# A change to a kernel

A Trainium2 kernel in raw Bass. Each change is traced through the code before it is run; then its result is given, and at the end why.

## The inputs

From the reference program:

~~~python
D_MODEL = 1024
BATCH = 1
SEQ = 256
DEPTH = 2
RET_WIDTH = D_MODEL // 2
RET_HEAD_DIM = 64
RET_HEADS = RET_WIDTH // RET_HEAD_DIM
DIFF_WIDTH = D_MODEL - RET_WIDTH
DIFF_HEAD_DIM = 64
DIFF_V_DIM = 2 * DIFF_HEAD_DIM
DIFF_HEADS = DIFF_WIDTH // DIFF_V_DIM
MIX_WIDTH = RET_WIDTH + DIFF_WIDTH
D_IN_PROJ = 4 * RET_WIDTH + 3 * DIFF_WIDTH
D_FF = -(-8 * D_MODEL // (3 * 256)) * 256
CHUNK = 128
Q_BLOCK = 128
EPS = 1e-6
CHUNK_2 = 64
HEAD_DIM = 64
NORM_EPS = 1e-6
A_HEADS = 4
A_W = A_HEADS * HEAD_DIM
A_LEFT_CHUNKS = 8
A_MAX_REL = 128
B_HEADS = 4
B_Q_LORA = 256
B_KV_LORA = 128
B_NOPE = 64
B_ROPE = 32
B_V = 64
ROPE_THETA = 10000.0
C_HEADS = 4
C_W = C_HEADS * HEAD_DIM
FORGET_BIAS_MEAN = 3.0
CONV_CH = 256
CONV_K = 31
N_BRANCH = 4
BRANCH_W = 256
D_FF_2 = 4 * D_MODEL
IN_SPLITS = (A_W, A_W, A_W,
             B_Q_LORA, B_KV_LORA, B_ROPE,
             C_W, C_W, C_W, C_HEADS,
             CONV_CH, CONV_CH)
IN_COLS = sum(IN_SPLITS)
_drawn_inputs = setup_inputs
def setup_inputs(seed=0):
    out = dict(first_inputs(seed))
    for name, value in second_inputs(seed + 1).items():
        if name != "x":
            out[name + "_2"] = value
    return out
def setup_inputs(seed=0):
    import zlib
    import numpy as np
    out = dict(_drawn_inputs(seed))
    spreads = {}
    factors = {'ret_norm_g': 4.038,
     'dq_norm_g': 3.789,
     'dk_norm_g': 3.652,
     'diff_norm_g': 3.439,
     'b_gate_2': 8.0,
     'rel_bias_2': 4.692,
     'g_q_lat_2': 8.0,
     'g_kv_lat_2': 7.835,
     'b_dw_2': 4.753,
     'g_conv_ln_2': 3.383,
     'b_conv_ln_2': 8.0}
    for name, (base, spread) in spreads.items():
        noise = np.random.default_rng([zlib.crc32(name.encode()), seed]).standard_normal(out[name].shape)
        drawn = base * np.exp(spread * noise) if base else spread * noise
        out[name] = __import__('jax').numpy.asarray(drawn.astype(out[name].dtype))
    for name, factor in factors.items():
        out[name] = (out[name] * factor).astype(out[name].dtype)
    return out
~~~

## The kernel

This version passes the check below. Parts that the changes do not touch are left out, as marked.

~~~python
from contextlib import ExitStack
import numpy as np
import concourse.bass as bass
from concourse import mybir
F32 = mybir.dt.float32
F32R = mybir.dt.float32r
I32 = mybir.dt.int32
ALU = mybir.AluOpType
ACT = mybir.ActivationFunctionType
AX = mybir.AxisListType
P = 128
SEQ = 256
R = SEQ // P
# ... lines 14 to 17 left out
NB = 512
RING = 4
AHEAD = 3
FILLS = (4, 2, 2)
LINE = 512
RETW, HD = 512, 64
RH = RETW // HD
DH, DVD = 4, 128
# ... lines 26 to 31 stand in the diff
    0, 256, 512, 768, 1024, 1152, 1184, 1440, 1696, 1952, 1956, 2212)
NBR, BW = 4, 256
FF2 = 4096
TAPS = 31
BQD = 96
CAD = 66
MASKED = -1e30
KTS1 = [4] * 14 + [4] * 4 + [4] * 22 + [4, 4, 4, 4, 4, 2] * 2
# ... lines 40 to 46 stand in the diff
OUT_OF = (0, 0, 1, 0)
PRODUCTS = ("G0", "U0", "U1", "G1", "B0", "G2", "B1", "G3", "B2", "G4", "B3", "G5", "B4", "G6", "B5", "B6", "G7", "B7")
KTS2 = [4] * 2 * len(COLS2)
# ... lines 50 to 52 left out
assert len(KTS2) % RING == 0
# ... lines 54 to 63 left out
def shape_constants():
# ... lines 65 to 69 left out
    ahead = t[None, :] - p[:, None]
# ... lines 71 to 76 left out
    for at, unit in ((C_MCH, 64), (C_MCA, 1)):
# ... lines 78 to 89 left out
S_X, S_XM, S_XR = 0, 4, 6
# ... lines 91 to 102 left out
class Place:
    def __init__(self, e):
        self.e, self.base, self.k = e, {}, {}
    def now(self, name):
        return self.base.get(name, 0) + self.k.get(name, 0)
    def next(self, name, n=1):
        self.k[name] = self.k.get(name, 0) + n
        return self.now(name)
    def index(self, name):
        return self.k.get(name, 0)
    def rounds(self, n, per):
        base, k = dict(self.base), dict(self.k)
        with self.e.Fori(0, n) as i:
            for name, by in per.items():
                self.base[name] = i * by + base.get(name, 0)
            yield i
            grown = {x: self.k[x] - k.get(x, 0) for x in self.k if self.k[x] != k.get(x, 0)}
            assert grown == {x: y for x, y in per.items() if y}, (self.e, grown, per)
        self.base = base
        self.k = {x: k.get(x, 0) + n * per.get(x, 0) for x in {*k, *per}}
    def layers(self, per, short=()):
        for l in range(DEPTH):
            k = dict(self.k)
            yield l
            grown = {x: self.k[x] - k.get(x, 0) for x in self.k if self.k[x] != k.get(x, 0)}
            left_out = dict(short) if l == DEPTH - 1 else {}
            due = {x: y - left_out.get(x, 0) for x, y in per.items() if y != left_out.get(x, 0)}
            assert grown == due, (self.e, grown, due)
def bcast(row, at, n):
    return bass.AP(row.tensor, at, [[0, P], [1, n]])
def build(nc, t, out):
    with ExitStack() as ctx:
        def sb(name, shape, dt=F32):
            return ctx.enter_context(nc.sbuf_tensor(name, shape, dt))
        def sem(name):
            return ctx.enter_context(nc.semaphore(name))
# ... lines 139 to 162 left out
        def over(name, shape, kb, dt=F32):
            n = 4
            for s in shape[1:]:
                n *= s
            at = int(kb * 1024)
            assert at + n <= arena_bytes, (name, at + n)
            return nc.alloc_sbuf_tensor_at(name, shape, dt, offset=base_at + at)
# ... lines 170 to 179 left out
        decay = [decay01[:, h % 6] if h % 6 < 2 else
                 proj1[:, h // 2 - 1, DQ + (h % 2) * 2 * SEQ:DQ + (h % 2 + 1) * 2 * SEQ] for h in range(RH)]
# ... lines 182 to 188 stand in the diff
        p_b = over("p_b", [P, R, 512], 8)
        term2 = over("term2", [P, R, NB], 8)
# ... lines 191 to 228 left out
        acc, turn, score = [bank[0:2], bank[2:4]], bank[4:6], bank[6:8]
# ... lines 230 to 247 left out
        acc_free = sem("acc_free")
        turned = sem("turned")
        turn_hi = sem("turn_hi")
        turn_free = sem("turn_free")
        scores = sem("scores")
# ... lines 253 to 260 left out
        squares = sem("squares")
# ... lines 262 to 264 left out
        act_done = sem("act_done")
# ... lines 266 to 275 left out
        pool_step = sem("pool_step")
        held = sem("held")
# ... lines 278 to 283 stand in the diff
        row_out = sem("row_out")
        row_added = sem("row_added")
# ... lines 286 to 292 left out
        def hold(e):
            e.sem_inc(held, 1)
        def rows_of(r):
            return slice(r * P, (r + 1) * P)
# ... lines 297 to 299 left out
        def _(sp):
# ... lines 301 to 304 left out
            def slab(*parts):
# ... lines 306 to 309 left out
                for (dst, src), landed in zip(parts, (slab_in[s], slab_rest_in[s])):
                    sp.dma_start(dst(w_raw[:, s]), src).then_inc(landed, 16)
            def rows(w, k0, n, c0, cols):
                def part(a, b):
                    src = w[(k0 + a) * P:(k0 + b) * P, bass.ds(c0, cols)]
                    return lambda s: s[:, a:b, 0:cols], src.rearrange("(c p) n -> p c n", p=P)
                if n == 1:
                    h = cols // 2
                    src = w[k0 * P:(k0 + 1) * P, :]
# ... lines 319 to 321 left out
            def halves(w, k0, c0):
                src = w[k0 * P:(k0 + 4) * P, bass.ds(c0, HALF)]
# ... lines 324 to 351 left out
            for l in q.layers(dict(slab=len(KTS2))):
# ... lines 353 to 381 left out
                for i in q.rounds(UPS // 4, dict(slab=4)):
                    for b in range(4):
                        src = w["w_up"][:, bass.ds(i * (2 * NB) + b * HALF, HALF)].rearrange("(c p) n -> p c n", p=P)
# ... lines 385 to 389 left out
            sp.wait_ge(acc_free, 2 + DEPTH * BLOCKS1 + DEPTH * BLOCKS2 - 1)
# ... lines 391 to 398 left out
        def _(pe):
            q = Place(pe)
            pe.sem_inc(slab_used, RING)
            def open_block():
                pe.wait_ge(acc_free, q.next("blk"))
                return acc[(q.index("blk") - 1) % 2]
            def read_out(blk):
                pe.wait_ge(acc_free, blk + 2)
            def slab_product(a, hi, lo, kts, cols, first, last, between=None):
                pe.wait_ge(lo_ready, q.next("slab") + RING)
                s = (q.index("slab") - 1) % RING
                for j, kt in enumerate(kts):
                    for r in range(R):
                        begin, end = first and j == 0, last and j == len(kts) - 1
# ... lines 413 to 429 left out
            def take_slab():
                pe.wait_ge(lo_ready, q.next("slab") + RING)
                return (q.index("slab") - 1) % RING
            def half_product(a, s, js, kts, first=False, last=False):
                for j, kt in zip(js, kts):
                    for r in range(R):
                        begin, end = first and j == js[0], last and j == js[1]
                        pe.matmul(a[r][:, :], hT_hi[:, kt, rows_of(r)], w_hi[:, s, j, :], start=begin, stop=False)
                        pe.matmul(a[r][:, :], hT_hi[:, kt, rows_of(r)], w_lo[:, s, j, :], start=False, stop=False)
                        mm = pe.matmul(a[r][:, :], hT_lo[:, kt, rows_of(r)], w_hi[:, s, j, :], start=False, stop=end)
                return mm
            def wide_block(cols=NB):
# ... lines 442 to 467 stand in the diff
                all_turned()
                a, last = open_block(), q.now("blk") - 1
                def turn_rest():
                    read_out(last)
                    turn_x(1)
                product(a, hT_hi, hT_lo, range(0, 4), cols, True, False, at_half(turn_rest))
                all_turned()
                product(a, hT_hi, hT_lo, range(4, 8), cols, False, True)
            def first_pair(product, by_tiles=False):
                pe.wait_ge(turn_free, q.now("turn"))
                last, turned_to, a = q.now("blk"), q.now("turn"), [open_block()]
                def turn_rest():
                    read_out(last)
                    pe.wait_ge(x_rest_in, 16)
                    turn_x(1)
# ... lines 483 to 494 left out
            def turn_pair(qsrc, ksrc):
                return turn_group([(qsrc(0), 0), (qsrc(1), P), (ksrc(0), 2 * P), (ksrc(1), 3 * P)])
            def score_bank():
                pe.wait_ge(scores_out, q.next("scores"))
                return score[(q.index("scores") - 1) % 2]
# ... lines 500 to 505 left out
            turn_group([(grows[:, :], 0)])
            fill(FILLS[1])
            pe.wait_ge(x_in, 32)
            turn_x(0)
            pe.wait_ge(lam_terms, 1)
            pe.matmul(score[0][:, 0:2 * DEPTH], ones[0:HD, :], lprod[0:HD, :], start=True, stop=True).then_inc(lam_sums, 1)
# ... lines 512 to 518 stand in the diff
                    for m in range(2):
                        b = score_bank()
                        pe.wait_ge(turn_free, group["diff", h] + 2)
# ... lines 522 to 524 left out
                        mm.then_inc(scores, 1)
                def turn_combined(h):
                    pe.wait_ge(dve_ready, q.next("dve"))
                    group["comb", h] = turn_group([(comb1[:, h % 2, r, kt * P:(kt + 1) * P], kt * SEQ + r * P)
                                                   for kt in range(R) for r in range(R)])
                def diff_values(h):
                    pe.wait_ge(turn_free, group["comb", h] + 2)
                    if h == 0:
                        read_out(projection[3])
                    pe.wait_ge(turn_free, q.next("turn"))
                    o = turn[(q.index("turn") - 1) % 2]
# ... lines 536 to 540 left out
                    mm.then_inc(turned, 1)
                def ret_scores(h):
# ... lines 543 to 548 left out
                    mm.then_inc(scores, 1)
                    item[h] = q.now("scores")
                def ret_values(j):
# ... lines 552 to 564 left out
                    mm.then_inc(turned, 1)
# ... lines 566 to 641 left out
                half_product(a[1], s[2], (0, 1), (4, 5), first=True)
# ... lines 643 to 646 left out
                pe.wait_ge(turn_free, turned_half + 2)
                half_product(a[0], s[1], (2, 3), (6, 7), last=True).then_inc(slab_used, 1)
# ... lines 649 to 677 stand in the diff
                              dict(turn=2)):
                projection = [q.now("blk") + n for n in range(len(COLS2) + 3)]
# ... lines 680 to 690 left out
                def pair_scores(h):
                    pe.wait_ge(scores_out, q.now("scores") + 2)
# ... lines 693 to 695 left out
                    for at, n, cols in ((0, 0, P), (P, 2 * P, 2 * P)):
                        at_q = slice(0, P) if n == 0 else slice(P, 2 * P)
                        for e in range(2):
# ... lines 699 to 701 left out
                            if n:
                                mm.then_inc(scores, 1)
                def head_scores(h):
                    g = h - 2
                    pe.wait_ge(scores_out, q.next("scores") + 1)
# ... lines 707 to 709 left out
                    pe.matmul(b[:, P:3 * P], s[:, P:2 * P], s[:, 2 * P:4 * P], start=True, stop=True).then_inc(scores, 1)
# ... lines 711 to 714 left out
                def pair_values(h):
                    pe.wait_ge(turn_free, group["probs", h] + 2)
                    if h == 1:
                        pe.wait_ge(scores_out, q.now("scores") + 2)
# ... lines 719 to 862 left out
                last = q.now("blk")
                first = [(open_block(), up_slab())]
# ... lines 865 to 890 left out
        def _(act):
# ... lines 892 to 896 left out
            act.activation(small[:, B_DF:B_DF + 32], small[:, B_DF:B_DF + 32], ACT.Exp).then_inc(act_done, 1)
# ... lines 898 to 900 left out
            def split_hi(kts=4):
                s = q.index("slab") % RING
                q.next("slab")
                n = q.next(f"in{s}", 16)
                act.wait_ge(slab_in[s], n)
                act.wait_ge(slab_rest_in[s], n)
                act.wait_ge(slab_used, q.now("slab"))
                act.copy(w_hi[:, s, 0:kts, :], w_raw[:, s, 0:kts, :]).then_inc(hi_ready, 1)
            def used(n):
                act.wait_ge(slab_used, q.next("used", n) + RING)
            def block_of():
                q.next("blk")
# ... lines 913 to 929 stand in the diff
                ins.then_inc(turn_hi, 1)
            def table_of(function):
                act.activation(spare[:, :], cst[:, C_ID:C_ID + 1], function)
            def square_x(b):
                for r in range(R):
                    ins = act.activation(junk[:, :], x[:, r, b * NB:(b + 1) * NB], ACT.Square,
                                         accum_out=stat[:, S_X + 2 * b + r:S_X + 2 * b + r + 1])
                    step(ins) if r == 0 else ins.then_inc(squares, 1)
                act.wait_ge(squares, q.next("squares"))
            def take_x1(gain):
                take_model((4, 5), gain)
                take_model((6, 7), gain)
                read_out(q.now("blk"))
                square_x(1)
            def added(b, gain, n=2):
                if b == 1:
                    take_model((0, 1), gain)
# ... lines 947 to 952 left out
            rstd = [stat[:, S_XR + r:S_XR + r + 1] for r in range(R)]
# ... lines 954 to 968 left out
            act.activation(lam[:, 0:4], score[0][:, 0:4], ACT.Exp).then_inc(act_done, 1)
# ... lines 970 to 972 left out
            act.copy(w_hi[:, 1, 0:2, :], w_raw[:, 1, 0:2, :]).then_inc(second_hi, 1)
            act.wait_ge(slab_rest_in[1], q.now("in1"))
            act.copy(w_hi[:, 1, 2:4, :], w_raw[:, 1, 2:4, :]).then_inc(hi_ready, 1)
            q.next("slab")
            for _ in range(AHEAD - 2):
                split_hi()
# ... lines 979 to 985 stand in the diff
            for l in q.layers(per1):
                ahead = iter(KTS1[AHEAD:] + KTS1[:AHEAD])
                def splits(n):
                    for _ in range(n):
                        split_hi(next(ahead))
                projection = [q.now("blk") + n for n in range(len(COLS1) + 1)]
                def take_proj(at, n, function=ACT.Copy):
                    used(n)
                    a = block_of()
                    act.wait_ge(acc_free, q.now("blk") + 1)
                    for r in range(R):
                        ins = act.activation(proj1[:, r, at:at + NB], a[r][:, :], function, scale=rstd[r])
                    ins.then_inc(acc_free, 1)
                def take(dst, src):
                    b = next_turn()
                    act.wait_ge(turn_free, q.now("turn") + 1)
                    act.copy(dst, src(b)).then_inc(turn_free, 1)
                def take_outputs(at):
                    take(mixed1[:, :, at:at + P], lambda b: b[:, 0:R * P].rearrange("p (r c) -> p r c", r=R))
                def take_pair(j, gain=None):
                    b = next_turn()
                    act.wait_ge(turn_free, q.now("turn") + 1)
                    if gain is None:
                        act.copy(qkT1[:, j, :], b[:, :]).then_inc(turn_free, 1)
                    else:
# ... lines 1011 to 1013 left out
                        act.copy(qkT1[:, j, SEQ:2 * SEQ], b[:, SEQ:2 * SEQ]).then_inc(turn_free, 1)
                def take_combined(h):
                    take(combT1[:, h % 2].rearrange("p r k -> p (r k)"), lambda b: b[:, :])
                def mixed_hi(kt, gain):
                    b = next_turn()
                    hold(act)
                    act.activation(hT_hi[:, kt:kt + 2, :], b[:, :].rearrange("p (c n) -> p c n", n=SEQ), ACT.Copy,
                                   scale=gcols[:, bass.ds(l + gain, 1)]).then_inc(turn_hi, 1)
                def decays(heads):
                    for h in heads:
                        act.activation(decay[h][:, 0:SEQ], cst[:, C_LOW:C_LOW + SEQ], ACT.Exp,
                                       scale=small[:, bass.ds(l * 8 + B_DB + h, 1)])
                        act.activation(decay[h][:, SEQ:2 * SEQ], cst[:, C_UP:C_UP + SEQ], ACT.Exp,
                                       scale=small[:, bass.ds(l * 8 + B_DF + h, 1)]).then_inc(decay_arg, 1)
                def exponentials(h):
                    act.wait_ge(soft_ready, q.next("soft"))
# ... lines 1030 to 1037 left out
                def square_outputs(at, cols):
                    act.wait_ge(turn_free, q.now("turn") + 2)
                    if at < NB:
                        act.sem_inc(outputs_in, 1)
                    act.activation(sqo[:, :, at % NB:at % NB + cols], mixed1[:, :, at:at + cols],
                                   ACT.Square).then_inc(squares, 1)
                    q.next("squares")
                def square_heads(n):
                    read_out(q.now("blk"))
                    act.activation(sq1[:, :, n * 512:(n + 1) * 512], proj1[:, :, (DQ, DK)[n]:(DQ, DK)[n] + 512],
                                   ACT.Square).then_inc(squares, 1)
                    q.next("squares")
                take_x1(l * 16)
                act.wait_ge(rstd_ready, q.next("rstd"))
# ... lines 1052 to 1096 left out
                act.wait_ge(scores_out, q.next("scores", 2 * DH + 2) + 2)
# ... lines 1098 to 1102 left out
                square_outputs(0, HALF)
# ... lines 1104 to 1112 left out
                square_outputs(HALF, HALF)
                mixed_hi(6, G_R)
                splits(1)
                added(0, l * 16 + 8)
# ... lines 1117 to 1141 stand in the diff
                used(6)
                block_of()
# ... lines 1144 to 1150 stand in the diff
            per2 = dict(heads=3, slab=len(KTS2), used=len(KTS2), blk=BLOCKS2, turn=TURNS2, soft=12, act_job=1,
                        rstd=4, squares=5, conv=1, hid=UPS, step=STEPS_ACT2,
                        **{f"in{s}": 16 * len(KTS2) // RING for s in range(RING)})
            for l in q.layers(per2, dict(used=8, slab=AHEAD, turn=2, **{f"in{s}": 16 for s in range(AHEAD)})):
                ahead = iter(KTS2[AHEAD:] + KTS2[:AHEAD])
                def splits(n):
                    for _ in range(n):
                        split_hi(next(ahead))
# ... lines 1159 to 1161 left out
                def take_block(dst, cols, scales, n):
                    used(n)
                    a = block_of()
                    act.wait_ge(acc_free, q.now("blk") + 1)
                    for r in range(R):
                        ins = act.activation(dst(r), a[r][:, 0:cols], ACT.Copy, scale=scales[r])
                    ins.then_inc(acc_free, 1)
# ... lines 1169 to 1171 left out
                def take_group(g):
# ... lines 1173 to 1175 left out
                    act.copy(qkT2[0:n, g % 3, :], b[0:n, :]).then_inc(turn_free, 1)
                def take_probs(h):
                    b = next_turn()
                    ordered()
                    act.copy(softT2[:, h % 2, :], b[:, 0:3 * P]).then_inc(turn_free, 1)
                def take_branch(dst):
                    act.wait_ge(heads_out, q.next("heads"))
                    act.copy(dst[:, :, :], score[1][:, :].rearrange("p (c n) -> p c n", n=SEQ)).then_inc(branch_hi, 1)
                def exponentials(h):
                    act.wait_ge(soft_ready, q.next("soft"))
# ... lines 1186 to 1191 left out
                def latents():
                    read_out(projection[4])
                    n = 0
                    for src in (p_b[:, :, QL - AV:QL - AV + 256], p_c[:, :, 0:P]):
                        for r in range(R):
# ... lines 1197 to 1199 left out
                            step(ins) if n < 4 else ins.then_inc(squares, 1)
# ... lines 1201 to 1205 left out
                    ins.then_inc(turn_hi, 1)
                    b = next_turn()
                    act.activation(lat_hi[:, 2, :], b[:, 0:SEQ], ACT.Copy,
                                   scale=ccols[:, bass.ds(l * 65 + 64, 1)]).then_inc(turn_hi, 1)
                def heads(first, end):
                    for h in range(first, end + 2):
# ... lines 1212 to 1225 left out
                        if h == end + 1 == 5:
                            act.wait_ge(act_job, q.next("act_job"))
                            step(act.activation(stat[:, S_A:S_A + 8], stat[:, S_A:S_A + 8], ACT.Exp))
                            act.activation(stat[:, S_A:S_A + 8], stat[:, S_A:S_A + 8], ACT.Ln,
                                           bias=1.0).then_inc(act_done, 1)
                            table_of(ACT.Tanh)
                        yield
                def side():
                    table_of(ACT.Exp)
                    read_out(projection[1])
                    act.activation(p_conv[:, :, 256:512], p_conv[:, :, 256:512], ACT.Tanh, scale=0.5).then_inc(act_done, 1)
# ... lines 1237 to 1274 left out
                def latent_product(n):
                    if n == 0:
                        act.wait_ge(rstd_ready, q.next("rstd"))
                    dst = (lambda r: qB[:, r].rearrange("p h d -> p (h d)"), lambda r: kvB[:, r, :])[n]
                    take_block(dst, (384, 512)[n], lat[n], 1)
                def gate(u):
                    used(2)
                    block_of()
                    read_out(q.now("blk"))
                    act.activation(gate2[:, u % 2], term2[:, :, :], ACT.Tanh, scale=0.5).then_inc(act_done, 1)
                    if u + 2 < 2 * NBR:
                        load_gate_bias(u + 2)
# ... lines 1287 to 1297 left out
                act.wait_ge(rstd_ready, q.next("rstd"))
# ... lines 1299 to 1317 left out
                def hidden_hi(at, j):
                    act.wait_ge(hid_ready, q.next("hid"))
                    act.copy(hid2T_hi[:, bass.ds(at, 2), :], sum2[j % 2][:, :, :]).then_inc(hid_hi, 1)
# ... lines 1321 to 1347 left out
            read_out(q.now("blk"))
            square_row(1)
            act.wait_ge(gained, 1)
            act.wait_ge(rstd_ready, q.next("rstd"))
            act.activation(outrow[:, 0, :], outrow[:, 0, :], ACT.Copy, scale=rstd[0]).then_inc(out_ready, 1)
            act.wait_ge(rstd_ready, q.next("rstd"))
            act.activation(outrow[:, 1, 0:NB], outrow[:, 1, 0:NB], ACT.Copy, scale=rstd[1]).then_inc(out_ready, 1)
# ... lines 1355 to 1358 left out
        def _(dve):
            q = Place(dve)
# ... lines 1361 to 1366 stand in the diff
                ins.then_inc(dve_step, 1)
                dve.wait_ge(dve_step, q.next("step"))
            def split_lo(kts=4):
                s = q.index("slab") % RING
                dve.wait_ge(hi_ready, q.next("slab"))
                dve.tensor_tensor(w_lo[:, s, 0:kts, :], w_raw[:, s, 0:kts, :],
                                  w_hi[:, s, 0:kts, :].bitcast(F32), ALU.subtract).then_inc(lo_ready, 1)
            def used(n):
                dve.wait_ge(slab_used, q.next("used", n) + RING)
# ... lines 1376 to 1386 stand in the diff
                return turn[(q.index("turn") - 1) % 2]
            def take_lo(dst, hi):
                b = next_hi()
                n = dst.shape[1] * dst.shape[2]
                dve.tensor_tensor(dst, b[:, 0:n].rearrange("p (c n) -> p c n", n=SEQ), hi.bitcast(F32),
# ... lines 1392 to 1404 stand in the diff
                    ins = dve.tensor_tensor(x[:, r, b * NB:(b + 1) * NB], x[:, r, b * NB:(b + 1) * NB],
                                            a[r][:, :], ALU.add)
                ins.then_inc(acc_free, 1)
            def mean(dst, src, n):
                dve.tensor_scalar(dst, src, 1.0 / n, EPS, ALU.mult, ALU.add).then_inc(mean_ready, 1)
            def mean_x():
                dve.wait_ge(squares, q.next("squares", 2))
                step(dve.tensor_tensor(stat[:, S_XM:S_XM + 2], stat[:, S_X:S_X + 2], stat[:, S_X + 2:S_X + 4], ALU.add))
                mean(stat[:, S_XM:S_XM + 2], stat[:, S_XM:S_XM + 2], D)
            def take_x1(gain):
                take_model((4, 5), gain)
                take_model((6, 7), gain)
                mean_x()
            def added(b, gain, n=2):
                if b == 1:
                    take_model((0, 1), gain)
# ... lines 1421 to 1423 left out
            def root():
                dve.wait_ge(rstd_ready, q.next("rstd"))
            def per_head(at, r, heads, width):
                return stat[:, at + r * heads:at + (r + 1) * heads].unsqueeze(2).to_broadcast([P, heads, width])
            rstd = [stat[:, S_XR + r:S_XR + r + 1] for r in range(R)]
# ... lines 1429 to 1448 left out
            slab_lo(0, slice(0, 1)).then_inc(lo_ready, 1)
            take_model((0, 1), 0)
            dve.wait_ge(first_hi, 2)
            slab_lo(0, slice(1, 2)).then_inc(first_lo, 1)
            take_model((2, 3), 0)
            dve.wait_ge(first_hi, 3)
            slab_lo(0, slice(2, 3)).then_inc(first_lo, 1)
            dve.wait_ge(hi_ready, q.next("slab"))
            slab_lo(0, slice(3, 4)).then_inc(first_lo, 1)
# ... lines 1458 to 1462 left out
            slab_lo(1, slice(0, 2))
            dve.wait_ge(hi_ready, q.next("slab"))
            slab_lo(1, slice(2, 4)).then_inc(lo_ready, 1)
# ... lines 1466 to 1471 left out
            for _ in range(AHEAD - 2):
                split_lo()
            dve.wait_ge(act_done, q.next("act_done", 2))
            dve.tensor_scalar(small[:, B_DF:B_DF + 32], small[:, B_DF:B_DF + 32], -1.0, None,
                              ALU.mult).then_inc(decays_in, 1)
            step(dve.tensor_tensor(lam[:, 0:DEPTH], lam[:, 0:DEPTH], lam[:, DEPTH:2 * DEPTH], ALU.subtract))
            step(dve.tensor_tensor(lam[:, 0:DEPTH], lam[:, 0:DEPTH], cst[:, C_LI:C_LI + DEPTH], ALU.add))
# ... lines 1479 to 1485 stand in the diff
                    for _ in range(n):
                        split_lo(next(ahead))
                def soften(h):
                    for m in range(2):
                        dve.wait_ge(scores, q.next("scores"))
                        slope = 2.0 ** (-8.0 * (h + 1) / DH)
# ... lines 1492 to 1494 left out
                    dve.wait_ge(scores_out, q.now("scores") + 2)
# ... lines 1496 to 1500 left out
                def combine(h):
# ... lines 1502 to 1513 left out
                    dve.sem_inc(dve_ready, 1)
                def retain(heads):
                    for h in heads:
                        dve.wait_ge(scores, q.next("scores"))
# ... lines 1518 to 1523 left out
                def means(at, src, heads, d):
                    dve.wait_ge(squares, q.next("squares"))
# ... lines 1526 to 1540 left out
                def mixed_lo(kt, gain):
                    dve.wait_ge(turn_free, q.now("turn") + 2)
                    b = next_hi()
                    lo_with_gain(hT_lo[:, kt:kt + 2, :], hT_hi[:, kt:kt + 2, :], b[:, :].rearrange("p (c n) -> p c n", n=SEQ),
                                 gcols[:, bass.ds(l + gain, 1)]).then_inc(turn_free, 1)
# ... lines 1546 to 1586 left out
                over_rms(v, v, S_PR, DH, DVD).then_inc(dve_ready, 1)
# ... lines 1588 to 1592 left out
                means(S_O, sqo[:, :, 0:HALF], 4, HD)
# ... lines 1594 to 1601 left out
                means(S_O + 8, sqo[:, :, HALF:NB], 4, HD)
                ret_half(1)
                splits(1)
                mixed_lo(6, G_R)
                added(0, l * 16 + 8)
# ... lines 1607 to 1639 stand in the diff
            for l in q.layers(dict(slab=len(KTS2), used=len(KTS2), row=1, blk=BLOCKS2, turn=TURNS2,
                                          turn_hi=2 + 1 + 4 + 4 + 4, squares=5, rstd=4, act_done=10, hid=UPS, scores=12,
                                          probs=12, branch_hi=3, layer_in=64, bgate0=64, bgate1=64, step=STEPS_DVE2),
                              dict(slab=AHEAD, turn=2, turn_hi=2)):
                ahead = iter(KTS2[AHEAD:] + KTS2[:AHEAD])
                def splits(n):
                    for _ in range(n):
                        split_lo(next(ahead))
                projection = [q.now("blk") + n for n in range(len(COLS2) + 3)]
                done = q.now("act_done")
                q.next("act_done", 2 + 2 * NBR)
# ... lines 1651 to 1653 left out
                def soften(h):
                    dve.wait_ge(scores, q.next("scores"))
# ... lines 1656 to 1659 left out
                    dve.wait_ge(scores_out, q.now("scores") + 2)
# ... lines 1661 to 1671 left out
                def lo_of_branch(n):
                    dve.wait_ge(branch_hi, q.next("branch_hi"))
                    dve.tensor_tensor(obT_lo[n][:, :, :], score[1][:, :].rearrange("p (c n) -> p c n", n=SEQ),
                                      obT_hi[n][:, :, :].bitcast(F32), ALU.subtract).then_inc(out_free, 1)
                def latents():
                    dve.wait_ge(squares, q.next("squares"))
# ... lines 1678 to 1686 left out
                    lo_with_gain(lat_lo[:, 2, :], lat_hi[:, 2, :], b[:, 0:SEQ],
                                 ccols[:, bass.ds(l * 65 + 64, 1)]).then_inc(turn_free, 1)
                def heads(first, end):
                    for h in range(first, end + 2):
# ... lines 1691 to 1701 left out
                        if h == end + 1 == 5:
                            dve.wait_ge(acc_free, projection[5] + 2)
# ... lines 1704 to 1710 left out
                def side():
                    dve.wait_ge(act_done, done + 1)
# ... lines 1713 to 1719 left out
                    dve.sem_inc(turn_free, 1)
# ... lines 1721 to 1773 left out
                def taps():
                    for k in range(TAPS):
                        for c in range(2):
                            w = ccols[:, bass.ds(l * 65 + 2 * k + c, 1)]
                            src = uT[:, c, k:k + SEQ]
# ... lines 1779 to 1796 left out
                def gate(u):
                    used(2)
                    a = block_of()
                    dve.wait_ge(acc_free, q.now("blk") + 1)
                    dve.wait_ge(bgate_in[u % 2], q.next(f"bgate{u % 2}", 16))
                    for r in range(R):
                        ins = dve.scalar_tensor_tensor(term2[:, r, :], a[r][:, :], rstd[r], bgate[:, u % 2, :],
                                                       ALU.mult, ALU.add)
                    ins.then_inc(acc_free, 1)
# ... lines 1806 to 2021 left out
~~~

## The check

Each version is built for the chip and then run in the instruction-level simulator with its race detector on. The run must end, and the outputs must be finite and agree with the reference within bounds. A version can fail by a data race, a semaphore race, a deadlock, NaN or inf, wrong values, a read of memory that it has not written, or a refusal by the build. The simulator fills memory that was never written with NaN and refuses most reads of bytes that still belong to an earlier tile.

## Change 1, to the kernel above

~~~diff
--- before.py
+++ after.py
@@ -26,6 +26,8 @@
 PROJ1 = 4 * RETW + 3 * 512
 RQ, RK, RV, RG, DQ, DK, DV = (i * 512 for i in range(7))
 FF1 = 2816
+PAIRS1 = -(-FF1 // 512)
+QUADS, QUAD = 4, 32
 HALF = NB // 2
 PROJ2 = 2468
 AQ, AK, AV, QL, KL, KR, CQ, CK, CV, CF, DVAL, DGATE = (
@@ -40,7 +42,7 @@
 assert len(KTS1) % RING == 0
 UPS = FF2 // HALF
 BLOCKS1, BLOCKS2 = 7 + 2 + 11 + 2, 5 + 2 + 16 + 2 + UPS + 2
-TURNS1, TURNS2 = 4 + 4 + 4 + 4 + 4 + 4 + 4 + 11 + 4 + 1, 2 + 1 + 1 + 10 + 12 + 1 + 1 + 4 + 4 + 4
+TURNS1, TURNS2 = 4 + 4 + 4 + 4 + 4 + 4 + 4 + 4, 2 + 1 + 1 + 10 + 12 + 1 + 1 + 4 + 4 + 4
 assert not (BLOCKS1 % 2 or TURNS1 % 2 or TURNS2 % 2)
 COLS2 = ((DVAL, 512), (AQ, 512), (AV, 512), (KL, 512), (KL + 512, DVAL - KL - 512))
 ORDER = (0, 2, 1, 3)
@@ -182,7 +184,8 @@
         hid1T_hi = over("hid1T_hi", [P, FF1 // P, SEQ], 0, F32R)
         hid1T_lo = over("hid1T_lo", [P, FF1 // P, SEQ], 22, F32R)
         gate1 = over("gate1", [P, R, HALF], 44)
-        hid1 = over("hid1", [P, R, HALF], 46)
+        hid1 = over("hid1", [P, 2, 2, R, P], 46)
+        hid1T = over("hid1T", [P, 4, SEQ], 50)
         p_conv = over("p_conv", [P, R, 512], 0)
         p_a = over("p_a", [P, R, 512], 4)
         gate2 = over("gate2", [P, 2, R, NB], 0)
@@ -278,6 +281,9 @@
         layer_in = sem("layer_in")
         bgate_in = [sem(f"bgate_in{i}") for i in range(2)]
         cross_ready = sem("cross_ready")
+        hid1_turned = sem("hid1_turned")
+        hid1_hi = sem("hid1_hi")
+        hid1_lo = sem("hid1_lo")
         hid_ready = sem("hid_ready")
         hid_hi = sem("hid_hi")
         hid_lo = sem("hid_lo")
@@ -442,26 +448,25 @@
                 a = open_block()
                 slab_product(a, hT_hi, hT_lo, range(0, 4), cols, True, False)
                 slab_product(a, hT_hi, hT_lo, range(4, 8), cols, False, True)
-            def turn_group(pieces, skip=0):
+            def turn_group(pieces):
                 pe.wait_ge(turn_free, q.next("turn"))
                 b = turn[(q.index("turn") - 1) % 2]
                 for src, col in pieces:
                     n, m = src.shape[0], src.shape[1]
                     tr = pe.transpose(b[0:m, col:col + n], src, ident[0:n, 0:n])
-                tr.then_inc(turned, 1 + skip)
-                q.next("turn", skip)
+                tr.then_inc(turned, 1)
                 return q.now("turn")
             def all_turned():
                 pe.wait_ge(turn_free, q.now("turn") + 2)
-            def turn_model(src, groups, skip=0):
+            def turn_model(src, groups):
                 for g in groups:
                     turn_group([(src[:, r, kt * P:(kt + 1) * P], (kt % 2) * SEQ + r * P)
-                                for kt in (2 * g, 2 * g + 1) for r in range(R)], skip if g == groups[-1] else 0)
-            def turn_x(b, skip=0):
-                turn_model(x, (2 * b, 2 * b + 1), skip)
-            def turn_added(skip=0):
+                                for kt in (2 * g, 2 * g + 1) for r in range(R)])
+            def turn_x(b):
+                turn_model(x, (2 * b, 2 * b + 1))
+            def turn_added():
                 read_out(q.now("blk") - 1)
-                turn_x(0, skip)
+                turn_x(0)
             def at_half(work):
                 return lambda j: work() if j == 1 else None
             def first_block(product, cols=NB):
@@ -512,7 +517,7 @@
             fill(FILLS[2])
             pe.wait_ge(rows_in, 16)
             turn_group([(crows[0:65, l, :], l * 65) for l in range(DEPTH)])
-            for l in q.layers(dict(slab=len(KTS1), blk=BLOCKS1, turn=TURNS1, scores=16, dve=9)):
+            for l in q.layers(dict(slab=len(KTS1), blk=BLOCKS1, turn=TURNS1, scores=16, dve=9, hid1=PAIRS1)):
                 projection = [q.now("blk") + n for n in range(len(COLS1) + 1)]
                 group, item = {}, {}
                 def diff_scores(h):
@@ -649,29 +654,21 @@
                 half_product(a[1], s[3], (2, 3), (2, 3))
                 turn_added()
                 half_product(a[1], s[2], (2, 3), (6, 7), last=True).then_inc(slab_used, 2)
-                def turn_hid1(blk):
-                    read_out(blk)
-                    turn_group([(hid1[:, r, c * P:(c + 1) * P], c * SEQ + r * P)
-                                for c in range(2) for r in range(R)])
                 first_block(slab_product)
-                for _i in q.rounds(5, dict(slab=4, blk=2, turn=2)):
+                for _i in q.rounds(5, dict(slab=4, blk=2)):
                     for _ in range(2):
                         wide_block()
-                        turn_hid1(q.now("blk") - 1)
-                earlier, last = q.now("turn"), q.now("blk")
+                turned_blocks = q.now("hid1")
+                q.next("hid1", PAIRS1)
                 for b in range(2):
                     a = open_block()
                     for n in range(6):
                         kts = range(4 * n, min(4 * n + 4, FF1 // P))
-                        if (b, n) == (0, 4):
-                            pe.wait_ge(turn_free, earlier + 2)
-                        if (b, n) == (0, 5):
-                            all_turned()
+                        if b == 0:
+                            pe.wait_ge(hid1_lo, turned_blocks + n + 2)
                         slab_product(a, hid1T_hi, hid1T_lo, kts, NB, n == 0, n == 5)
-                        if (b, n) == (0, 0):
-                            turn_hid1(last)
                         if b == 1 and n == 1:
-                            turn_added(skip=1)
+                            turn_added()
             pe.wait_ge(consts_in, 16)
             for l in q.layers(dict(slab=len(KTS2), blk=BLOCKS2, turn=TURNS2, scores=12, pool=2, dve=6, hid=UPS,
                                           scaled=12, conv=1, out=3),
@@ -913,17 +910,15 @@
                 return acc[(q.index("blk") - 1) % 2]
             def read_out(blk):
                 act.wait_ge(acc_free, blk + 2)
-            def next_turn(skip=0):
-                act.wait_ge(turned, q.next("turn") + skip)
-                b = turn[(q.index("turn") - 1) % 2]
-                q.next("turn", skip)
-                return b
+            def next_turn():
+                act.wait_ge(turned, q.next("turn"))
+                return turn[(q.index("turn") - 1) % 2]
             def take_hi(dst):
                 b = next_turn()
                 n = dst.shape[1] * dst.shape[2]
                 act.copy(dst, b[:, 0:n].rearrange("p (c n) -> p c n", n=SEQ)).then_inc(turn_hi, 1)
-            def take_model(src_tiles, gain=None, skip=0):
-                b = next_turn(skip)
+            def take_model(src_tiles, gain=None):
+                b = next_turn()
                 for j, kt in enumerate(src_tiles):
                     g = gcols[:, bass.ds(gain + kt, 1)]
                     ins = act.activation(hT_hi[:, kt, :], b[:, j * SEQ:(j + 1) * SEQ], ACT.Copy, scale=g)
@@ -979,7 +974,7 @@
             act.dma_start(cst[:, C_TRI:C_W], t["consts"][:, C_TRI:C_W]).then_inc(consts_in, 16)
             act.wait_ge(x_rest_in, 16)
             per = dict(slab=len(KTS1), used=len(KTS1), blk=BLOCKS1, turn=TURNS1,
-                       soft=DH, rstd=7, squares=9, scores=16,
+                       soft=DH, rstd=7, squares=9, scores=16, hid1=PAIRS1,
                        **{f"in{s}": 16 * len(KTS1) // RING for s in range(RING)})
             per1 = dict(per, step=STEPS_ACT1)
             loop4 = dict(slab=4, used=4, blk=2, **{f"in{s}": 16 for s in range(RING)})
@@ -1117,25 +1112,32 @@
                 added(1, l * 16 + 8)
                 splits(1)
                 take_x1(l * 16 + 8)
-                def gate(first=False):
+                def gate():
                     used(2)
                     a = block_of()
+                    read_out(q.now("blk") - 1)
                     for r in range(R):
                         ins = act.activation(gate1[:, r, :], a[r][:, 0:HALF], ACT.Silu, scale=rstd[r])
                     ins.then_inc(act_done, 1)
                 splits(2)
                 act.wait_ge(rstd_ready, q.next("rstd", 6))
-                for i in q.rounds(5, dict(loop4, turn=2)):
-                    for j in range(2):
-                        gate()
-                        split_hi()
-                        split_hi()
-                        take_hi(hid1T_hi[:, bass.ds(i * 4 + 2 * j, 2), :])
+                def turned_hi(at, n):
+                    act.wait_ge(hid1_turned, q.next("hid1"))
+                    act.copy(hid1T_hi[:, bass.ds(at, n), :], hid1T[:, 0:n, :]).then_inc(hid1_hi, 1)
+                gate()
+                splits(2)
+                for i in q.rounds(5, dict(loop4, hid1=1)):
+                    gate()
+                    split_hi()
+                    split_hi()
+                    gate()
+                    split_hi()
+                    turned_hi(i * 4, 4)
+                    split_hi()
                 for _ in range(20):
-                    next(ahead)
-                gate()
-                take_hi(hid1T_hi[:, 20:22, :])
-                splits(6)
+                    assert next(ahead) == 4
+                turned_hi(20, 2)
+                splits(4)
                 act.wait_ge(angles_in, 1)
                 act.activation(rope[:, :, :, :], angles[:, :, :, :], ACT.Sin)
                 splits(2)
@@ -1144,7 +1146,7 @@
                 read_out(q.now("blk"))
                 square_x(0)
                 take_model((0, 1), l * 16 + 16)
-                take_model((2, 3), l * 16 + 16, skip=1)
+                take_model((2, 3), l * 16 + 16)
                 splits(4)
                 used(6)
                 block_of()
@@ -1361,6 +1363,7 @@
             dve.sem_inc(lo_ready, RING)
             dve.sem_inc(acc_free, 2)
             dve.sem_inc(turn_free, 2)
+            dve.sem_inc(hid1_lo, 1)
             dve.sem_inc(scores_out, 2)
             dve.sem_inc(out_free, 1)
             def step(ins):
@@ -1376,11 +1379,9 @@
             def block_of():
                 q.next("blk")
                 return acc[(q.index("blk") - 1) % 2]
-            def next_turn(skip=0):
-                dve.wait_ge(turned, q.next("turn") + skip)
-                b = turn[(q.index("turn") - 1) % 2]
-                q.next("turn", skip)
-                return b
+            def next_turn():
+                dve.wait_ge(turned, q.next("turn"))
+                return turn[(q.index("turn") - 1) % 2]
             def next_hi():
                 q.next("turn")
                 dve.wait_ge(turn_hi, q.next("turn_hi"))
@@ -1392,13 +1393,12 @@
                                   ALU.subtract).then_inc(turn_free, 1)
             def lo_with_gain(lo, hi, src, gain):
                 return dve.scalar_tensor_tensor(lo, src, gain, hi.bitcast(F32), ALU.mult, ALU.subtract)
-            def take_model(tiles, gain, skip=0):
+            def take_model(tiles, gain):
                 b = next_hi()
                 for j, kt in enumerate(tiles):
                     ins = lo_with_gain(hT_lo[:, kt, :], hT_hi[:, kt, :], b[:, j * SEQ:(j + 1) * SEQ],
                                        gcols[:, bass.ds(gain + kt, 1)])
-                ins.then_inc(turn_free, 1 + skip)
-                q.next("turn", skip)
+                ins.then_inc(turn_free, 1)
             def add_x(b):
                 a = block_of()
                 for r in range(R):
@@ -1479,7 +1479,7 @@
             step(dve.tensor_scalar(lam[:, 0:DEPTH], lam[:, 0:DEPTH], -1.0, None, ALU.mult))
             loop4 = dict(slab=4, used=4, blk=2)
             for l in q.layers(dict(slab=len(KTS1), used=len(KTS1), blk=BLOCKS1, turn=TURNS1,
-                                          turn_hi=4 + 4 + 11 + 4, squares=9, rstd=7, act_done=11, scores=16,
+                                          turn_hi=4 + 4 + 4, hid1=PAIRS1, squares=9, rstd=7, act_done=11, scores=16,
                                           decay=RH, probs=DH, gated=2, step=STEPS_DVE1)):
                 ahead = iter(KTS1[AHEAD:] + KTS1[:AHEAD])
                 def splits(n):
@@ -1607,33 +1607,60 @@
                 added(1, l * 16 + 8)
                 splits(1)
                 take_x1(l * 16 + 8)
-                def up():
+                def up(slot):
                     used(2)
                     a = block_of()
                     dve.wait_ge(act_done, q.next("act_done"))
                     for r in range(R):
-                        ins = dve.scalar_tensor_tensor(hid1[:, r, :], a[r][:, HALF:NB], rstd[r], gate1[:, r, :],
+                        ins = dve.scalar_tensor_tensor(hid1[:, slot, :, r, :],
+                                                       a[r][:, HALF:NB].rearrange("p (c t) -> p c t", c=2), rstd[r],
+                                                       gate1[:, r, :].rearrange("p (c t) -> p c t", c=2),
                                                        ALU.mult, ALU.mult)
                     ins.then_inc(acc_free, 1)
                 splits(3)
                 root()
                 hold(dve)
-                for i in q.rounds(5, dict(loop4, turn=2, turn_hi=2, act_done=2)):
-                    for j in range(2):
-                        up()
-                        split_lo()
-                        split_lo()
-                        take_lo(hid1T_lo[:, bass.ds(i * 4 + 2 * j, 2), :], hid1T_hi[:, bass.ds(i * 4 + 2 * j, 2), :])
+                def turn_hid1(first, end, n=2):
+                    for at in range(first, end):
+                        here, there = (slice(k * QUAD, (k + 1) * QUAD) for k in divmod(at, QUADS))
+                        ins = dve.transpose(
+                            hid1T[there, 0:2 * n, :].rearrange("p k (r t) -> p (k r) t", r=R)[:, :, here],
+                            hid1[here, 0:n, :, :, :].rearrange("p n c r t -> p (n c r) t")[:, :, there])
+                    if end == QUADS * QUADS:
+                        ins.then_inc(hid1_turned, 1)
+                def written():
+                    dve.wait_ge(acc_free, q.now("blk") + 2)
+                    dve.wait_ge(hid1_lo, q.now("hid1") + 1)
+                def turned_lo(at, n):
+                    dve.wait_ge(hid1_hi, q.next("hid1"))
+                    dve.tensor_tensor(hid1T_lo[:, bass.ds(at, n), :], hid1T[:, 0:n, :],
+                                      hid1T_hi[:, bass.ds(at, n), :].bitcast(F32), ALU.subtract).then_inc(hid1_lo, 1)
+                up(0)
+                splits(2)
+                for i in q.rounds(5, dict(loop4, hid1=1, act_done=2)):
+                    up(1)
+                    split_lo()
+                    written()
+                    turn_hid1(0, 8)
+                    split_lo()
+                    turn_hid1(8, 16)
+                    dve.wait_ge(hid1_turned, q.now("hid1") + 1)
+                    up(0)
+                    split_lo()
+                    turned_lo(i * 4, 4)
+                    split_lo()
                 for _ in range(20):
-                    next(ahead)
-                up()
-                take_lo(hid1T_lo[:, 20:22, :], hid1T_hi[:, 20:22, :])
-                splits(7)
+                    assert next(ahead) == 4
+                written()
+                turn_hid1(0, 16, 1)
+                splits(1)
+                turned_lo(20, 2)
+                splits(4)
                 used(6)
                 add_x(0)
                 splits(1)
                 take_model((0, 1), l * 16 + 16)
-                take_model((2, 3), l * 16 + 16, skip=1)
+                take_model((2, 3), l * 16 + 16)
                 splits(4)
                 used(6)
                 add_x(1)
~~~

### Trace

1. Hunks in order.
- Constants: `PAIRS1 = -(-FF1 // 512)` = 6, `QUADS, QUAD = 4, 32`. `TURNS1` goes from 44 to 32.
- Arena: `hid1` becomes [P,2,2,R,P] at 46 KiB, and a new `hid1T` [P,4,SEQ] sits at 50 KiB.
- Semaphores `hid1_turned`, `hid1_hi`, `hid1_lo` are added.
- PE: the `skip` arguments go, the `turn_hid1` transposes go, and the down projection waits on `hid1_lo`.
- ACT: `skip` goes, `gate` gains a `read_out`, and `turned_hi` copies from `hid1T`.
- DVE: `hid1_lo` starts at 1, `skip` goes, `up(slot)` appears, 32×32 transposes go from `hid1` to `hid1T`, and `turned_lo` follows.

2. Space. `hid1` is 2·2·2·128·4 = 4096 bytes, 46 to 50 KiB. `hid1T` is 4·256·4 = 4096 bytes, 50 to 54 KiB. `gate1` ends at 46 and `hid1T_lo` at 44, so the printed feed-forward buffers are disjoint. `assert at + n <= arena_bytes` guards the end. Other tenants of 48 to 54 KiB are in left-out lines; they stay open. The `angles` buffer that ACT reads in this phase is awaited with `angles_in, 1` in both layers, so its data lives through a whole layer; its place is unseen.

3. Count of turns. Removed are 11 groups and one skip: 44 − 12 = 32, which is even as asserted. `turn_hi` falls from 23 to 12 on DVE. PE, ACT and DVE all use `TURNS1`. The three skips that made the 11 turns an even 12 leave together. Closed.

4. Do the transposes put every element in its place? For `at`, `here = at // 4` and `there = at % 4` in 32s. The input is `hid1[here, 0:n]` viewed as (n c r) by t, sliced at `there`: 32 tokens by 8 blocks by 32 features for n=2. The output is `hid1T[there, 0:2*n]` viewed as (k r) by t, sliced at `here`: 32 features by 8 blocks by 32 tokens. Block (n,c,r) meets (k = 2n+c, r), so feature 32·there+i of tile k lands on its own partition, at token r·128 + 32·here + j. The strides merge: k is 256 and r is 128 elements. Partitions come from dim 0 alone, and later dims stay inside the row.

5. Is the instruction legal? The Trainium skill's Vector engine page says the DVE transpose works in 32×32 blocks to SBUF, which is exactly what each block is. There is one SBUF input, so the two-input quadrant hang cannot arise; differing quadrants of input and output only hold the start. Sixteen cases of (here, there) cover the 4×4 grid that a single instruction would not cross. In `up`, the operands are [P,2,128] each, one PSUM input and one SBUF tensor.

6. Tile numbering. ACT and DVE do block 0 first, then trip i does blocks 2i+1 and 2i+2. `up(0)` before the loop fills slot 0 with block 0. Trip 0: `up(1)` is block 1, the transposes take slots 0 and 1 (blocks 0, 1 = tiles 0..3), and `turned_lo(0, 4)` follows. Trip 2: slot 0 holds block 4 and slot 1 block 5, tiles 8..11 = 4i. Trip 4: blocks 8 and 9, tiles 16..19; its `up(0)` is block 10. After the loop, `turn_hid1(0, 16, 1)` and `turned_lo(20, 2)` take block 10. All 22 tiles are written.

7. DVE read after its own write: does the transpose see `hid1` landed? `up` ends with `ins.then_inc(acc_free, 1)`, and `written()` waits for `acc_free` at `blk + 2`, which is 2 initial plus all blocks taken. The skill's Vector page requires a semaphore for a same-engine read-after-write, and this is one. The reading of `hid1T` by `turned_lo` follows `hid1_turned` at hid1+1 in the loop. In the tail it follows `hid1_hi`, which ACT raises only after `hid1_turned`. Only the sixteenth transpose increments; the earlier ones precede it on a strict FIFO engine.

8. Overwrites. `up(0)` in a trip overwrites slot 0, after `dve.wait_ge(hid1_turned, q.now("hid1") + 1)`. The next `up(1)` follows the same wait. `hid1T` is overwritten only after `hid1_lo` reaches hid1+1: first trip 1 (initial), trip 2 value 3 = 1 + two pairs, tail 6. `turned_lo` itself waited for ACT's `hid1_hi`, so ACT's read is finished too. In layer 1 the base is 6 and the wait 7, equal to 1+6.

9. `gate1`: formerly ACT's wait on `turned` put `up` behind it. Does ACT now overwrite `gate1` while DVE reads it? `read_out(q.now("blk") - 1)` waits for acc_free of the preceding block, whose increment is that `up`. Closed there. `act_done` is 11 per layer: one gate plus ten, and two per trip on DVE.

10. PE: `turned_blocks + n + 2`. Pair n makes `hid1_lo` equal 1 + base + n + 1, the same value. n=0 needs 2 and n=5 needs 7, in layer 0. kts 4n..4n+3 are pair n's tiles; n=5 has 20, 21. For b = 1 nothing further is needed. `hid1T_hi` precedes `hid1_lo` through `hid1_hi`. Each trip of PE takes 2 blocks and 4 slabs, matching `rounds`.

11. Slabs. ACT: 2 + 20 + 4 = 26 = the former 20 + 6; DVE: 2 + 20 + 1 + 4 = 27 = 20 + 7. Blocks 0..10 use slabs 18..39; the 2-tile slabs are 45 and 51. The plain reading is that the loop splits slabs 25..44, all of 4 tiles, which `assert next(ahead) == 4` checks. Four splits a trip keep the ring slot and `in{s}` constant.

12. Deadlock? After block n two splits come, of slabs five and six past its first, and these need slabs up to block n+1's first used. Trip: after `up(1)`, which needs ACT's first gate and the PE's slabs, DVE reaches `turn_hid1(8, 16)` needing from the others only the hi part for each `split_lo`, which ACT supplies between its gates. DVE's `up(0)` needs ACT's second gate, which needs only `up(1)`. ACT's third split needs slab use, then `turned_hi` needs `hid1_turned`, already raised. DVE's `turned_lo` then proceeds.
Tail: DVE transposes, then its `splits(1)` waits for hi of slab 45, which ACT gives after `turned_hi(20, 2)`; that waits on the transposes already issued. Slab 45 needs 41 used, the down projection's second, which waits for pair 1. Slabs 45 to 48 need 41 to 44 used, which wait for pairs 1 to 4 only. No cycle.

13. Semaphore races. `hid1_turned`, `hid1_lo` come from DVE alone and `hid1_hi` from ACT alone. `acc_free` at blk+2 needs every block's increment, so no other increment can meet it.

14. Weighing. No printed line gives a fault. The riskiest new access is the transposes' write of `hid1T` over the previous pair, closed by `dve.wait_ge(hid1_lo, q.now("hid1") + 1)`. What remains is the unseen tenants of 48 to 54 KiB and the builder's acceptance of the 3-D transpose operands. The forecast is a pass.

Verdict before the run: it passes the check (chance of passing: 79 in 100).

### Result

The version passed the check. It also gave the right result on a Trainium2 chip.

## Why change 1 passed

A near version failed with a data race:

~~~text
RaceCondition: Single-core race (core 0)
WRITE(hid1_61) without proper synchronization with prior op READ(hid1_61) which is DVE instruction #161, but this WRITE is only synchronized with DVE instructions through #159.
Prior Instruction I-9668 : DVE StreamTranspose wait:S[acc_free]>=R[DVE_tmp_9665] out=[dt.float32@hid1T_62_set:[[1024, 32], [128, 8], [1, 32]]] in=[dt.float32@hid1_61_set:[[1024, 32], [128, 8], [1, 32]]] 
[cut]
~~~

From that version to this one:

~~~diff
--- before.py
+++ after.py
@@ -666,5 +666,5 @@
                         kts = range(4 * n, min(4 * n + 4, FF1 // P))
                         if b == 0:
-                            pe.wait_ge(hid1_lo, turned_blocks + n + 1)
+                            pe.wait_ge(hid1_lo, turned_blocks + n + 2)
                         slab_product(a, hid1T_hi, hid1T_lo, kts, NB, n == 0, n == 5)
                         if b == 1 and n == 1:
@@ -1364,4 +1364,5 @@
             dve.sem_inc(acc_free, 2)
             dve.sem_inc(turn_free, 2)
+            dve.sem_inc(hid1_lo, 1)
             dve.sem_inc(scores_out, 2)
             dve.sem_inc(out_free, 1)
@@ -1630,4 +1631,5 @@
                 def written():
                     dve.wait_ge(acc_free, q.now("blk") + 2)
+                    dve.wait_ge(hid1_lo, q.now("hid1") + 1)
                 def turned_lo(at, n):
                     dve.wait_ge(hid1_hi, q.next("hid1"))
@@ -1643,4 +1645,5 @@
                     split_lo()
                     turn_hid1(8, 16)
+                    dve.wait_ge(hid1_turned, q.now("hid1") + 1)
                     up(0)
                     split_lo()
~~~

The place most easily broken is `up(0)` inside the loop. It writes slot 0 of `hid1` just after sixteen `dve.transpose` instructions have read both slots, all on the Vector engine. Neither the write's `acc_free` increment nor its wait on `act_done` covers those reads.

`dve.wait_ge(hid1_turned, q.now("hid1") + 1)` keeps it right. The sixteenth transpose increments `hid1_turned` on completion, and the Trainium skill calls this engine strict FIFO.

The near version lacked that line. Its message reports a WRITE of `hid1_61` not ordered after a READ of it by DVE StreamTranspose I-9668, instruction #161, with synchronization only through #159. That transpose has eight 32-wide blocks, so it belongs to the loop, and it carries the `acc_free` wait, so it is likely the first after `written()`. The printed part of the message does not name the writer. In the printed code only `up` writes `hid1`, and any other call of it that follows transposes also follows a `turned_lo`, which waited on `hid1_hi` and so on `hid1_turned`; that leaves `up(0)` in the loop.

The rule comes from the message: for the race detector, program order on the Vector engine does not order a compute instruction's write after an earlier compute instruction's read there. The skill page measures only same-engine read-after-write hazards without a semaphore, not this direction.

The other differing lines order a second reuse: transposes overwriting `hid1T` after `turned_lo` has read it. Whether that alone would be reported is not run.

The trace in hindsight. Step 8 decided it: it took up the rewrite of slot 0 and closed it with `dve.wait_ge(hid1_turned, q.now("hid1") + 1)`, the line whose absence the near run punished. Step 14 named the `hid1T` rewrite as riskiest instead; the message concerns `hid1`.

False in step 12: "which needs only `up(1)`". `gate` first calls `used(2)`, so the second gate also needs the PE's slab products, and two `split_hi` calls stand before it. The absence of a deadlock still holds. Also wrong, without effect on the forecast, is step 5's "differing quadrants of input and output only hold the start": in the skill's model an operand's quadrant is compared with that of the earlier instruction's input or output, not input with output.

Step 2 on the tenants of 48 to 54 KiB, and step 11's slabs 25 to 44, rested on left-out lines. The pass settles the build's acceptance of the transpose operands and shows no harmful overlap.

To carry over. When transposes move to the Vector engine and their source slot is refilled by that same engine, check that a wait that covers the last transpose, on its own semaphore or through another engine that waited for it, or an explicit drain, stands before the refill. A wait on the data's arrival does not cover that reuse unless the engine that signals the arrival had itself waited for the last transpose.
